# A change to a kernel

A Trainium2 kernel in raw Bass. Each change is traced through the code before it is run; then its result is given, and at the end why.

## The inputs

From the reference program:

~~~python
D_MODEL = 1024
BATCH = 1
SEQ = 1024
DEPTH = 2
SC_GROUPS = 8
SC_GROUP_DIM = 64
SC_WIDTH = SC_GROUPS * SC_GROUP_DIM
CONV_WIDTH = 3
ATT_HEADS = 8
HEAD_DIM = 64
IDX_HEADS = 4
IDX_DIM = 64
TOPK_MAX = 256
Q_BLOCK = 128
ROT_DIM = HEAD_DIM // 4
ROPE_THETA = 500000.0
IDX_SCALE = (IDX_HEADS * IDX_DIM) ** -0.5
ATT_SCALE = HEAD_DIM ** -0.5
SG_GROUPS = 8
SG_GROUP_DIM = 64
SG_WIDTH = SG_GROUPS * SG_GROUP_DIM
SG_CHUNK = 128
GLA_HEADS = 4
GLA_DK = 64
GLA_DV = 128
GLA_RANK = 16
GLA_CHUNK = 64
GATE_NORMALIZER = 16.0
D_FF = 2816
EPS = 1e-6
LN_EPS = 1e-5
N_EVEN = (DEPTH + 1) // 2
N_ODD = DEPTH // 2
EVEN_SIZES = (3 * SC_WIDTH, ATT_HEADS * HEAD_DIM, HEAD_DIM, HEAD_DIM, IDX_HEADS * IDX_DIM, IDX_DIM, IDX_HEADS)
EVEN_COLS = int(sum(EVEN_SIZES))
EVEN_SPLIT = tuple(int(c) for c in np.cumsum(EVEN_SIZES)[:-1])
EVEN_MIX = SC_WIDTH + ATT_HEADS * HEAD_DIM
ODD_COLS = int(sum(ODD_SIZES))
ODD_SPLIT = tuple(int(c) for c in np.cumsum(ODD_SIZES)[:-1])
def setup_inputs(seed: int = 0) -> dict:
    key = jax.random.key(seed)
    ks = iter(jax.random.split(key, 32))
    def nrm(shape, scale):
        return jax.random.normal(next(ks), shape, jnp.float32) * scale
    def gain(shape):
        return 1.0 + nrm(shape, 0.1)
    x = nrm((BATCH, SEQ, D_MODEL), 1.0)
    offsets = jax.random.randint(next(ks), (BATCH, 1), 0, 1024, dtype=jnp.int32)
    positions = jnp.arange(SEQ, dtype=jnp.int32)[None, :] + offsets
    return {
        'x': x,
        'positions': positions,
        'ev_norm': gain((N_EVEN, D_MODEL)),
        'ev_w_in': nrm((N_EVEN, D_MODEL, EVEN_COLS), D_MODEL ** -0.5),
        'sc_conv_w': nrm((N_EVEN, CONV_WIDTH, SC_WIDTH), CONV_WIDTH ** -0.5),
        'q_norm': gain((N_EVEN, HEAD_DIM)),
        'k_norm': gain((N_EVEN, HEAD_DIM)),
        'ev_w_out': nrm((N_EVEN, EVEN_MIX, D_MODEL), EVEN_MIX ** -0.5),
        'od_norm': gain((N_ODD, D_MODEL)),
        'od_w_in': nrm((N_ODD, D_MODEL, ODD_COLS), D_MODEL ** -0.5),
        'sg_ln_g': gain((N_ODD, SG_WIDTH)),
        'sg_ln_b': nrm((N_ODD, SG_WIDTH), 0.1),
        'sg_w': nrm((N_ODD, SG_GROUPS, SG_CHUNK, SG_CHUNK), SG_CHUNK ** -0.5),
        'sg_b': gain((N_ODD, SG_GROUPS, SG_CHUNK)),
        'gla_w_gate': nrm((N_ODD, GLA_RANK, GLA_HEADS * GLA_DK), GLA_RANK ** -0.5),
        'gla_b_gate': nrm((N_ODD, GLA_HEADS * GLA_DK), 0.1),
        'gla_o_norm': gain((N_ODD, GLA_DV)),
        'od_w_out': nrm((N_ODD, ODD_MIX, D_MODEL), ODD_MIX ** -0.5),
        'ffn_norm': gain((DEPTH, D_MODEL)),
        'ffn_w_up': nrm((DEPTH, D_MODEL, 2 * D_FF), D_MODEL ** -0.5),
        'ffn_conv_w': nrm((DEPTH, CONV_WIDTH, 2 * D_FF), CONV_WIDTH ** -0.5),
        'ffn_conv_b': nrm((DEPTH, 2 * D_FF), 0.01),
        'ffn_w_down': nrm((DEPTH, D_FF, D_MODEL), D_FF ** -0.5),
    }
def setup_inputs(seed=0):
    import zlib
    import numpy as np
    out = dict(_drawn_inputs(seed))
    spreads = {}
    factors = {'q_norm': 5.163, 'k_norm': 4.957, 'gla_b_gate': 4.522, 'ffn_conv_b': 6.054}
    for name, (base, spread) in spreads.items():
        noise = np.random.default_rng([zlib.crc32(name.encode()), seed]).standard_normal(out[name].shape)
        drawn = base * np.exp(spread * noise) if base else spread * noise
        out[name] = __import__('jax').numpy.asarray(drawn.astype(out[name].dtype))
    for name, factor in factors.items():
        out[name] = (out[name] * factor).astype(out[name].dtype)
    return out
~~~

## The kernel

This version passes the check below. Parts that the changes do not touch are left out, as marked.

~~~python
from contextlib import ExitStack
import concourse.bass as bass
from concourse import mybir
F32 = mybir.dt.float32
F16 = mybir.dt.float16
I32 = mybir.dt.int32
U8 = mybir.dt.uint8
ALU = mybir.AluOpType
ACT = mybir.ActivationFunctionType
AX_X = mybir.AxisListType.X
P = 128
D = 1024
T = 1024
KT = D // P
NB = T // P
# ... lines 16 to 33 left out
GH, DK, DV, RANK, GC = 4, 64, 128, 16, 64
NCH = T // GC
LEVELS = 6
# ... lines 37 to 63 left out
def build(nc, t, out):
    ctx = ExitStack()
    with ctx:
# ... lines 67 to 73 left out
        xT = sb("xT", [P, KT, T])
        h_hi = sb("h_hi", [P, KT, T], F16)
        h_lo = sb("h_lo", [P, KT, T], F16)
        stage = sb("stage", [P, 2, 1024])
        w_scaled = sb("w_scaled", [P, 1024])
        work = sb("work", [P, 4, T])
        stat = sb("stat", [P, 2, T])
# ... lines 81 to 110 left out
        q_st = view(0, [HEADS, T], F16)
        iq_st = view(4096, [IH, T], F16)
        iq_and_keys = view(4096, [IH + 4, T], F16)
        key_rows = view(6144, [4, T], F16)
# ... lines 115 to 141 left out
        mix_hi = view(13344, [KT, T], F16)
        mix_lo = view(17440, [KT, T], F16)
        att = view(21536, [2, T])
# ... lines 145 to 171 left out
        hid_hi = Rows([view(4608 + 512 * k, [T], F16) for k in range(6)])
        hid_lo = Rows([view(7680 if k == 0 else 1536 + 512 * k, [T], F16) for k in range(6)])
# ... lines 174 to 184 left out
        q_f, k_f = view(0, [2, T]), view(2048, [2, T])
        o_f = view(0, [GH, T])
        wmT = view(8192, [SG_GROUPS, P])
        ln_g, ln_b = view(9216, [SG]), view(9728, [SG])
        cum = [view(9216, [T]), view(20512, [T])]
        sg_bias = view(10240, [4, P])
        sg_rows = stat[:, 1, :].rearrange("p (g s) -> p g s", s=P)
        r01, r23 = view(10752, [2, T]), view(21536, [2, T])
# ... lines 193 to 199 left out
        scaled_parts = view(13344 + 2048, [2, 2, T], F16)
# ... lines 201 to 204 left out
        qb = [view(19488, [T]), view(8192, [T])]
# ... lines 206 to 209 left out
        level_mask = sb("level_mask", [P, LEVELS + 1, P], mybir.dt.uint8)
# ... lines 211 to 250 left out
        mask_step, MASK_STEPS = sem("mask_step"), 4 + 2 * LEVELS
# ... lines 252 to 275 left out
        lv_diff, lv_exp, lv_ready, lv_done, lv_taken = (sem("lv_diff"), sem("lv_exp"), sem("lv_ready"), sem("lv_done"),
# ... lines 277 to 401 left out
        def late_half(row, lv):
            size = GC >> lv
            return row.rearrange("p (n c) -> p n c", c=size)[:, :, size // 2:]
# ... lines 405 to 414 left out
        def doubled(par):
            apart = IK0 - K0
            keys = tm[:, par, IK0 + HD - 2 * apart:IK0 + HD].rearrange("p (a c) -> p a c", a=2)[:, :, apart - HD:]
            return keys.unsqueeze(2).broadcast_to([P, 2, 2, HD])
# ... lines 419 to 555 left out
        def _(pool):
# ... lines 557 to 579 left out
            rs(G.tensor_tensor(ang[:, 1, :].rearrange("p (b i) -> p b i", i=8), freq.unsqueeze(1).broadcast_to([P, NB, 8]),
                               ang[:, 0, 0:NB].unsqueeze(2).broadcast_to([P, NB, 8]), ALU.mult))
# ... lines 582 to 631 left out
            def norm_lows(n, m0=0, m1=2 * KT):
                for m in range(m0, m1):
                    hf, k = divmod(m, KT)
# ... lines 635 to 661 left out
                G.tensor_tensor(sums[:, 0, :], sums_a[:, 0, :], gate[:, 0, :], ALU.subtract).then_inc(su_sum, 1)
                pool.wait_ge(su_sum, X0 + 4 * j + 3)
                G.tensor_tensor(sums[:, 1, :], gate[:, 1, :], sums[:, 0, :], ALU.subtract).then_inc(su_sum, 1)
                G.tensor_tensor(lo[:, A11:A12 + 1, :], gate, hi[:, A11:A12 + 1, :], ALU.subtract).then_inc(su_read, 1)
            def su_low_sums(layer, p):
                nk = tiles_of(p)
                sums_a = w_scaled[:, 0:2 * nk * P].rearrange("p (s c) -> p s c", s=2)
                hi, lo = set_parts(layer, p)
                pool.wait_ge(su_hi, hi_count(layer, p))
                pool.wait_ge(su_sum, X0 + 4 * cross_of(layer, p) + 4)
                G.tensor_tensor(lo[:, S1:S3 + 1, :], sums_a, hi[:, S1:S3 + 1, :], ALU.subtract)
                G.tensor_tensor(lo[:, S2:S4 + 1, :], sums_b(nk), hi[:, S2:S4 + 1, :], ALU.subtract).then_inc(su_split, 1)
            def first_low(layer, u):
                hi, lo = (a[su_of(layer, FIRST) % 2][4][:, 2 * u:2 * u + 2, :].rearrange("p b c -> p (b c)") for a in (set_hi, set_lo))
                if u == 0:
                    pool.wait_ge(gate_high, GATE_HIGH0 + layer + 1)
                else:
                    pool.wait_ge(su_hi, hi_count(layer, FIRST))
                G.tensor_tensor(lo, raw_of(FIRST, u), hi, ALU.subtract).then_inc((gate_low, su_read)[u], 1)
            def second_low(layer, u):
                hi, lo = (a[su_of(layer, SECOND) % 2][4][:, 2 * u:2 * u + 2, :].rearrange("p b c -> p (b c)") for a in (set_hi, set_lo))
                pool.wait_ge(su_hi, hi_count(layer, SECOND) - 1 + u)
                G.tensor_tensor(lo, raw_of(SECOND, u), hi, ALU.subtract).then_inc((su_read, su_read_up)[u], 1)
            def top_low(layer, i, n_hi, op):
                pool.wait_ge(t_hi, X0 + 4 * layer + n_hi)
                src = plain_h[:, (8, 0, 12)[op]:(8, 0, 12)[op] + 4, :]
                G.tensor_tensor(top_lo[:, op], src, top_hi[:, op], ALU.subtract).then_inc(t_low, 1)
            def split_woven(down_words):
                for n, (kind, i) in enumerate(WOVEN, unit0["down0c_and_tm"]):
                    s, u = n % 2, i % 2
                    if (kind, i) == ("tm", 0):
                        pool.wait_ge(prod_done, 7 * cross_of(1, 0))
                        pool.wait_ge(cross_step, 5 * cross_of(1, 0))
                        pool.dma_start(sg_rows, t["sg_w"][0].rearrange("g t s -> t g s")).then_inc(odd_landed, 16)
                        pool.dma_start(ln_g, t["sg_ln_g"][0].partition_broadcast(P)).then_inc(odd_landed, 16)
                        pool.dma_start(ln_b, t["sg_ln_b"][0].partition_broadcast(P)).then_inc(odd_landed, 16)
                        sgb = t["sg_b"][0].rearrange("(i g) t -> g i t", g=2)
                        for g in range(2):
                            pool.dma_start(sg_bias[HD * g:HD * (g + 1)], sgb[g].partition_broadcast(HD)).then_inc(odd_landed, 16)
                        pool.dma_start(w_gate[0:RANK], t["gla_w_gate"][0]).then_inc(odd_landed, 16)
                        pool.dma_start(gl_w.rearrange("p (k m) -> p k m", m=RANK),
                                       od_w.rearrange("(k p) c -> p k c", p=P)[:, :, GL0:GL0 + RANK]).then_inc(odd_landed, 16)
                    if kind == "tm":
                        split(n, s, stage[:, s, :], w_scaled[:], otw_hi[:, i, :], otw_lo[:, i, :], hi_by_act=i in TM_HIGH_BY_ACT)
                    else:
                        words = down_words if kind == "down" else KT * P
                        late = kind == "down" and i >= 6
                        hi, lo = (tail_hi[u], tail_lo[u]) if late else (w_hi[:, u, 0:words], w_lo[:, u, 0:words])
                        ring = None if late else ring0["down0c"] + (i if kind == "down" else 6 + i)
                        split(n, s, stage[:, s, 0:words], w_scaled[:, 0:words], hi, lo, ring)
            def ffn_split(layer):
                split_up(layer)
                norm_lows(1 + 2 * layer, 0, KT)
                first_low(layer, 0)
                norm_lows(1 + 2 * layer, KT, 2 * KT)
                first_low(layer, 1)
                second_low(layer, 0)
                second_low(layer, 1)
# ... lines 720 to 725 stand in the diff
                su_low_sums(layer, 1)
                for p in range(2, NI):
                    su_first(layer, p)
                    su_second(layer, p)
                    if p != LAST_DOWN + 1:
                        su_low_sums(layer, p)
                nf = GROUPS[-1][1]
                pool.wait_ge(su_split, cross_of(layer, NI - 1) + 1)
                pool.wait_ge(prod_done, 7 * (cross_of(layer, LAST_DOWN) + 1))
                if layer == 0:
                    split_woven(nf * P)
                    return
                for m in range(KT):
                    split_ring(unit0["down1c"] + m, m, nf * P, ring0["down1c"] + m)
            for i, k in enumerate(TW_BY_POOL):
                pool.wait_ge(x_landed[k], 32)
                if i:
                    pool.wait_ge(tw_split_pool, i)
                nc.gpsimd.tensor_scalar(w_scaled[:, 0:EV_TM], tw_raw[k], W_SCALE, 1.0, ALU.mult, ALU.mult).then_inc(w_parts, 2)
                pool.wait_ge(w_parts, 2 * i + 2)
                pool.wait_ge(tw_hi_made, k + 1)
                nc.gpsimd.tensor_tensor(tw_lo[:, k, :], w_scaled[:, 0:EV_TM], tw_hi[:, k, :], ALU.subtract).then_inc(tw_split_pool, 1)
            pool.wait_ge(gain_landed, 32)
            nc.gpsimd.tensor_copy(qk_gain[:, 0:HEADS * HD].rearrange("p (h d) -> p h d", d=HD),
                                  qk_raw[:, 0:HD].unsqueeze(1).broadcast_to([P, HEADS, HD])).then_inc(gain_made, 1)
            nc.gpsimd.tensor_copy(qk_gain[:, HEADS * HD:], qk_raw[:, HD:2 * HD]).then_inc(gain_made, 1)
            pool.sem_inc(w_parts, 16 - 2 * len(TW_BY_POOL))
            pool.wait_ge(tw_split_pool, len(TW_BY_POOL))
            pool.sem_inc(w_split, len(TW_BY_POOL))
            norm_lows(0)
            split_section("ev_sc", 6, 2, peeled=6)
            split_section("ev_out_a", 2, 4, words=lambda u: EARLY_KS * P)
            for b in range(2, NB):
                c, L = SEARCH.index(b), P * (b + 1)
                s, value, capped = score[b], srch[:, S_BACK, c:c + 1], work[:, b % 2, :]
                pool.wait_ge(ranked, b - 1)
                nc.gpsimd.tensor_scalar(s, s, value, -PENALTY, ALU.is_le, ALU.mult).then_inc(pick_step, 1)
                pool.wait_ge(pick_step, 2 * (b - 2) + 1)
                nc.gpsimd.tensor_tensor(s, s, capped[:, 0:L], ALU.add).then_inc(pick_step, 1)
                pool.wait_ge(pick_step, 2 * (b - 2) + 2)
                nc.gpsimd.tensor_tensor(s[:, 1:L], s[:, 1:L], capped[:, 0:L - 1], ALU.subtract).then_inc(picked, 1)
            split_section("ev_out", 2, 3, words=lambda u: (KT - EARLY_KS) * P)
            split_tail("ev_out", 6, (KT - EARLY_KS) * P)
            ffn_split(0)
            split_section("od_r_b", 2, 1, peeled=2)
            pool.wait_ge(wm_copied, 2)
            nc.gpsimd.affine_select(out=wmT, in_=wmT, compare_op=ALU.is_ge, fill=0.0, base=0,
                                    pattern=[[0, SG_GROUPS], [1, P]], channel_multiplier=-1).then_inc(wm_ready, 1)
            pool.wait_ge(odd_landed, 16 * 7)
            pool.wait_ge(w_split, unit0["od_r_b"] + 2)
            hi2, lo2 = gl_hi.rearrange("p k m -> p (k m)"), gl_lo.rearrange("p k m -> p (k m)")
            nc.gpsimd.tensor_scalar(w_scaled[:, 0:P], gl_w, W_SCALE, 1.0, ALU.mult, ALU.mult).then_inc(gl_parts, 1)
            nc.gpsimd.tensor_scalar(hi2, gl_w, W_SCALE, 1.0, ALU.mult, ALU.mult).then_inc(gl_parts, 1)
            pool.wait_ge(gl_parts, 2)
            nc.gpsimd.tensor_tensor(lo2, w_scaled[:, 0:P], hi2, ALU.subtract).then_inc(gl_split, 1)
            pool.wait_ge(gl_split, 1)
            for name in ("od_u", "od_kq"):
                split_section(name, 2, 2)
            for j in range(6):
                n, s = unit0["od_out_a"] + j, j % 2
                if j == 0:
                    pool.wait_ge(sg_step, 4)
                    pool.wait_ge(z_done, 2)
                if j == 2:
                    pool.wait_ge(cum_ready, 2)
                    for p in range(2):
                        pool.wait_ge(kq_copied, 3 + p)
                        nc.gpsimd.tensor_tensor(kq_prod[:, p, :], k_f[:, p, :], q_f[:, p, :], ALU.mult).then_inc(prod_ready, 1)
# ... lines 794 to 799 stand in the diff
            split_tail("od_out_b", 4, 4 * P)
            ffn_split(1)
        @block.tensor
        def _(pe):
            mm, tr = nc.tensor.matmul, nc.tensor.transpose
            pe.wait_ge(consts_made, 3)
            tr(ps[:, 6, 0:NB], pos_f[0:NB, :], ident[0:NB, 0:NB]).then_inc(pos_turned, 1)
            for b in range(NB):
                pe.wait_ge(x_landed[b], 16)
                for g in range(2):
                    n = 2 * b + g
                    if n >= 4:
                        pe.wait_ge(x_evict, n - 3)
                    for j in range(4):
                        k = 4 * g + j
                        last = tr(ps[:, n % 4, j * P:(j + 1) * P], x_tok[:, b, k * P:(k + 1) * P], ident[:])
                    last.then_inc(x_turned, 1)
            pe.wait_ge(vec_landed, 16 * 6)
            tr(ps[:, 5, 0:NVEC], vrows[0:NVEC, :], ident[0:NVEC, 0:NVEC]).then_inc(vec_turned, 1)
            def spread(n, hf):
                pe.wait_ge(rstd_ready, 2 * n + hf if n else 1)
                for j in range(4):
                    b = 4 * hf + j
                    last = tr(ps[:, 7 - hf, j * P:(j + 1) * P], rms8[:, b:b + 1].broadcast_to([P, P]), ident[:])
                last.then_inc(rstd_spread, 1)
            def norm_sums(n, hf):
                blocks = range(4 * hf, 4 * hf + 4)
                pe.wait_ge(sq_added, sq_base(n) + 8 + 2 * hf)
                for b in blocks:
                    last = mm(ps[:, 6, b:b + 1], ssq[:, b * P:(b + 1) * P], ones[:, 0:1], start=True, stop=True)
                last.then_inc(ssq_summed, 1)
            def wait_tile(n, hf, k):
                upto = [low_by_pool(n, k) for m in range(hf) for k in range(KT)] + [low_by_pool(n, j) for j in range(k + 1)]
                before = h_parts(n - 1, 1) if n else (0, 0)
                if low_by_pool(n, k):
                    pe.wait_ge(h_ready_pool, before[1] + upto.count(True))
                else:
                    pe.wait_ge(h_ready, before[0] + upto.count(False))
            def wait_half(n, hf):
                by_dve, by_pool = h_parts(n, hf)
                if by_pool:
                    pe.wait_ge(h_ready_pool, by_pool)
                pe.wait_ge(h_ready, by_dve)
            def first_two_units(n):
                for hf in range(2):
                    for k in range(KT):
                        wait_tile(n, hf, k)
                        for slot in range(2):
                            wh = k_of(w_hi[:, slot, :], 8)[:, k, :]
                            wl = k_of(w_lo[:, slot, :], 8)[:, k, :]
                            for pss, (w, a) in enumerate(((wh, h_hi), (wh, h_lo), (wl, h_hi))):
                                last = mm(pair(slot)[:, hf * HALF:(hf + 1) * HALF], w, a[:, k, hf * HALF:(hf + 1) * HALF],
                                          start=(k == 0 and pss == 0), stop=(k == KT - 1 and pss == 2))
                            if hf == 1 and k == KT - 1:
                                last.then_inc(unit_done, 1)
                        if hf == 0 and k == 2:
                            norm_sums(n, 1)
# ... lines 857 to 1023 left out
            def odd():
# ... lines 1025 to 1099 left out
                def chunk_updates(p):
                    pe.wait_ge(kk_copied, p + 1)
                    pe.wait_ge(kq_copied, 3 + p)
                    for c in range(2):
                        for b in range(NB - c):
                            for hh in range(2):
                                h = 2 * p + hh
                                last = mm(pair(2 * p + c)[DK * hh:DK * (hh + 1), b * P:(b + 1) * P],
                                          kk_tok[p][GC * c:GC * (c + 1), b, hh * DK:(hh + 1) * DK],
                                          gv[GC * c:GC * (c + 1), b, h * DV:(h + 1) * DV], start=True, stop=True)
# ... lines 1110 to 1142 left out
                def half_unit(piece):
                    j, part = divmod(piece, 2)
# ... lines 1145 to 1161 left out
                for n in range(2 * LEVELS):
                    lv, p = divmod(n, 2)
# ... lines 1164 to 1168 left out
                    for hh in range(2):
                        r = slice(DK * hh, DK * (hh + 1))
                        for b in range(NB):
                            hi, lo = (scaled_parts[r, p, part, b * P:(b + 1) * P] for part in range(2))
                            for i, (left, right) in enumerate([(hi, hi), (hi, lo), (lo, hi)]):
                                last = mm(ps[:, 4 * p + hh, b * GC:(b + 1) * GC], left, late_half(right, lv), start=(i == 0), stop=(i == 2))
# ... lines 1175 to 1177 left out
                def out_block(h):
                    p, r = h // 2, slice(DK * (h % 2), DK * (h % 2 + 1))
                    dst = pair(HEAD_PAIR[h])
                    pe.wait_ge(lv_taken, 2 * LEVELS - 1 + p)
# ... lines 1182 to 1187 left out
                    for n in range(NCH):
                        c = slice(GC * (n % 2), GC * (n % 2 + 1))
                        last = mm(dst[c, n // 2 * P:(n // 2 + 1) * P], qb[p][r, n * GC:(n + 1) * GC], state[r, p, n, :],
# ... lines 1191 to 1314 left out
            for n in range(12):
                pe.wait_ge((a_cg, a_prod, a_f)[n % 3], 1)
                if n >= 4:
                    i0, g0 = divmod(n - 4, 3)
# ... lines 1319 to 1333 left out
            def scores(n):
                b, h = divmod(n, HEADS)
# ... lines 1336 to 1356 left out
            def weigh(n):
                b, h = divmod(n, HEADS)
# ... lines 1359 to 1368 left out
            for n in range(HEADS * NB):
                b, h = divmod(n, HEADS)
# ... lines 1371 to 1394 left out
        def _(act):
# ... lines 1396 to 1447 left out
            def high(n, m):
                hf, k = divmod(m, KT)
# ... lines 1450 to 1565 left out
            for bit in range(SEARCH_BITS):
                i, r = divmod(bit, 8)
# ... lines 1568 to 1588 left out
            for n in range(HEADS * NB + 1):
                b, h = divmod(n, HEADS)
# ... lines 1591 to 1594 left out
                if n >= 1:
                    b, h = divmod(n - 1, HEADS)
# ... lines 1597 to 1717 left out
            def odd():
# ... lines 1719 to 1756 left out
                def gate_exps(p):
                    act.wait_ge(dk_diff, p + 1)
                    A(work[:, 2 + p, :], work[:, 2 + p, :], ACT.Exp, scale=G).then_inc(dk_exp, 1)
                    if p == 0:
                        A(qb[0], cum[0], ACT.Exp, scale=G).then_inc(q_exp, 1)
                    A(chunk_decay[:, p, :], cum[p].rearrange("p (n c) -> p n c", c=GC)[:, :, GC - 1], ACT.Exp,
# ... lines 1763 to 1776 left out
                def level_exp(n):
                    act.wait_ge(lv_diff, n + 1)
                    A(work[:, n % 2, :], work[:, n % 2, :], ACT.Exp, scale=G).then_inc(lv_exp, 1)
                def level_high(n):
                    act.wait_ge(lv_ready, {1: 3, 2: 2}.get(n, n + 1))
# ... lines 1782 to 1798 left out
                A(qb[1], cum[1], ACT.Exp, scale=G).then_inc(q_exp, 1)
# ... lines 1800 to 1805 left out
                def take_rectangles(n):
                    lv, p = divmod(n, 2)
                    size = GC >> lv
# ... lines 1809 to 1812 left out
                    for s in range(P // size):
                        rows = slice(s * size, s * size + size // 2)
                        last = A(attn[rows, 2 * p:2 * p + 2, :, s * size + size // 2:(s + 1) * size],
                                 ps[rows, 4 * p:4 * p + 2, :].rearrange("p a (b c) -> p a b c", b=NB)
                                 [:, :, :, s * size // 2:(s + 1) * size // 2], ACT.Copy)
# ... lines 1818 to 1827 left out
                for n in range(2 * LEVELS):
                    if 0 < n and n + 2 < 2 * LEVELS:
# ... lines 1830 to 1832 left out
                    if n + 4 < 2 * LEVELS:
# ... lines 1834 to 1874 left out
        def _(dve):
# ... lines 1876 to 1894 left out
            for lv in range(1, LEVELS + 1):
                size = float(GC >> (lv - 1))
                ms(V.tensor_scalar(iota_t, iota_g, size / 2, None, ALU.is_ge))
                ms(V.scalar_tensor_tensor(out=level_mask[:, lv, :], in0=iota_g, scalar=size, in1=iota_t,
                                          op0=ALU.is_lt, op1=ALU.mult))
            for n in range(2 * NB):
                b, g = divmod(n, 2)
# ... lines 1902 to 1930 left out
            def norm(n, gain, name=None, pairs=None):
# ... lines 1932 to 1944 left out
                def low(m):
                    hf, k = divmod(m, KT)
# ... lines 1947 to 1957 left out
                for m in range(2 * KT):
                    hf, k = divmod(m, KT)
# ... lines 1960 to 2002 left out
            def tm_rotate(b):
# ... lines 2004 to 2013 left out
                st(V.tensor_tensor(heads, heads, rms9[:, b % 2, 0:9].unsqueeze(2).broadcast_to([P, 9, HD]), ALU.mult))
                st(V.tensor_tensor(cur[:, 0:n9], cur[:, 0:n9], qk_gain[:], ALU.mult))
                groups = [(Q0, 0, NH_NORM), (IQ0, NH_NORM, IH + 1)]
                for c0, r0, nh in groups:
                    g = cur[:, c0:c0 + nh * HD].rearrange("p (h d) -> p h d", d=HD)
                    ra, rb = rot_a[:, r0:r0 + nh, :], rot_b[:, r0:r0 + nh, :]
                    def tab(r, lo, hi):
                        return r[:, b:b + 1, lo:hi].broadcast_to([P, nh, hi - lo])
# ... lines 2022 to 2182 left out
            def rank(b):
# ... lines 2184 to 2187 left out
                V.tensor_tensor_scan(work[:, b % 2, 0:L], equal_row[:, 0:L], srch[:, S_COUNT, c:c + 1].broadcast_to([P, L]),
# ... lines 2189 to 2197 left out
            def mixer_taps(i):
                tap = VEC_AT["sc_conv"]
                dve.wait_ge(a_tap, i + 1)
                for j in (1, 0):
                    s = 2 - j
                    V.scalar_tensor_tensor(out=work[:, 2, s:], in0=work[:, 1, 0:T - s],
# ... lines 2204 to 2216 left out
            def mixer_part(bit):
                if bit >= EARLY_BIT:
                    add_early(bit - EARLY_BIT)
                i, r = divmod(bit, 8)
# ... lines 2221 to 2231 left out
            def output(b):
# ... lines 2233 to 2236 left out
                V.tensor_tensor(o_tok[:].rearrange("p (h d) -> p h d", d=HD), ps[:, 6, :].rearrange("p (h d) -> p h d", d=HD),
                                sums[:, b % 2, :].unsqueeze(2).broadcast_to([P, HEADS, HD]), ALU.mult).then_inc(o_ready, 1)
            def attend():
                for n in range(HEADS * NB + 2):
                    b, h = divmod(n, HEADS)
                    if n < HEADS * NB:
# ... lines 2243 to 2246 left out
                        if n >= 2:
                            dve.wait_ge(p_turned, head_tiles[divmod(n - 2, HEADS)][-1] + 1)
                        V.tensor_tensor_reduce(att[:, h % 2, 0:L], pair(h % 2)[:, 0:L], score[b][:], -ATT_SCALE,
                                               -CAUSAL_FILL, ALU.add, ALU.min, low2[:, h % 2:h % 2 + 1]).then_inc(masked_max, 1)
                    if n >= 2:
                        b1, h1 = divmod(n - 2, HEADS)
# ... lines 2253 to 2286 left out
            def ffn(layer):
# ... lines 2288 to 2310 left out
                def conv(f, taps=None):
                    for g in taps or ((0, 1) if f < 3 else (1, 0)):
# ... lines 2313 to 2315 left out
                        for j in (1, 0):
                            t0, tap = 2 - j, f + (2 * j + g) * FT
                            V.scalar_tensor_tensor(out=acc[:, t0:], in0=y[:, 0:T - t0], scalar=fvec[:, layer, tap:tap + 1],
# ... lines 2319 to 2346 left out
                def chain_begin(f):
                    hidden(f)
                    if not blocked(f):
                        return
                    sums(f, T2 if f % 2 else T1)
                def chain_end(f):
                    at = 4 * bank_set(f)
                    x, z, y, v = (ps[:, at + b, :] for b in range(4))
                    if not blocked(f):
                        dve.wait_ge(hid_hi_done, hid_high_at[layer, f, "all"])
                        V.tensor_tensor(hid_lo.rows[f - LAST], pair(2 * bank_set(f) + 1), hid_hi.rows[f - LAST],
                                        ALU.subtract).then_inc(hid_done, 1)
                    elif f % 2:
                        low(f, B21, ps[:, at + 2:at + 4, :], two=True)
                        dve.wait_ge(hid_hi_done, hid_high_at[layer, f, T2])
                        dve.wait_ge(low_made, low_at(layer, f, B21))
                        sums(f, T3)
                        low(f, T2, z)
                        dve.wait_ge(t_sum, t_at(layer, f, T3))
                        dve.wait_ge(low_made, low_at(layer, f, T2))
                        sums(f, T4)
                        low(f, T3, v)
                        low(f, T4, z, last=True)
                    elif not late(f):
                        low(f, B11, y)
                        dve.wait_ge(kept, kept_at(layer, f, T1))
                        low(f, T1, v, last=True)
                def late_low(f):
                    low(f, B11, work[:, 0, :].rearrange("p (a c) -> p a c", a=2), last=True, two=True)
                def add_tiles(p, u):
                    _, g, i = ITEMS[p]
                    j, m = cross_of(layer, p), 2 * i + u
                    dve.wait_ge(cross_step, 5 * j + (C12, C21)[u])
                    dve.wait_ge(prod_done, 7 * j + (P2, P4)[u])
                    V.scalar_tensor_tensor(out=xT[:, m, :], in0=pair(2 * bank_of(p) + u), scalar=W_UNSCALE, in1=xT[:, m, :],
                                           op0=ALU.mult, op1=ALU.add).then_inc(x_added, 1)
                def split_sums(p):
                    nk = tiles_of(p)
                    sums_a = w_scaled[:, 0:2 * nk * P].rearrange("p (s c) -> p s c", s=2)
                    hi, lo = set_parts(layer, p)
                    dve.wait_ge(su_hi, hi_count(layer, p))
                    dve.wait_ge(su_sum, X0 + 4 * cross_of(layer, p) + 4)
                    dve.wait_ge(su_read, X0 + su_of(layer, p) + 1)
                    V.tensor_tensor(lo[:, S1:S3 + 1, :], sums_a, hi[:, S1:S3 + 1, :], ALU.subtract)
                    V.tensor_tensor(lo[:, S2:S4 + 1, :], sums_b(nk), hi[:, S2:S4 + 1, :], ALU.subtract).then_inc(su_split, 1)
                def top_low_fourth():
                    dve.wait_ge(t_hi, X0 + 4 * layer + 4)
                    dve.wait_ge(t_low, X0 + 3 * layer + 2)
                    V.tensor_tensor(b_of(h_lo, 0, 1), n21, b_of(h_hi, 0, 1), ALU.subtract).then_inc(t_low, 1)
                top_sum(0)
                conv(0)
                top_sum(1)
                chain_begin(0)
                top_sum(2)
                top_sum(3)
                chain_end(0)
                dve.wait_ge(t_hi, X0 + 4 * layer + 2)
# ... lines 2404 to 2410 stand in the diff
                    f, before = tile_of(p), tile_of(p - 1)
                    short_after_up = f is None and before is not None and tiles_of(p) == 2
                    if f is not None and late(f - 1):
                        late_low(f - 1)
                    cross(p, U2)
                    if p == 0:
                        top_low_fourth()
                    if short_after_up:
                        conv(before, (0,))
                    elif before is not None:
                        chain_begin(before)
                    cross(p, U3)
                    cross(p, C22)
                    if short_after_up:
                        chain_begin(before)
                    if before is not None:
                        chain_end(before)
                    if p == LAST_DOWN:
                        split_sums(p + 1)
                    cross(p, C21)
                    if f is None:
                        add_tiles(p, 1)
                    cross(p, C12)
                    if f is None:
                        add_tiles(p, 0)
                    elif p + 1 < NI and tiles_of(p + 1) == 2:
                        conv(f, (1,))
                    else:
                        conv(f)
                chain_begin(FT - 1)
                chain_end(FT - 1)
                residual(f"down{layer}c", 2 if layer == 0 else None, 2 * bank_set(FT - 2))
            def odd():
                last_pair = 2 * bank_set(FT - 2)
                norm(2, VEC_AT["od_norm"], "down0c", (last_pair, last_pair + 1))
                def tm(b, par, b1):
                    row = vv[:, bass.ds(b, 1), :].rearrange("p a c -> p (a c)")
                    dve.wait_ge(otm_gelu, b1)
                    V.tensor_scalar(vstat[:, 1, bass.ds(b, 1)], vstat[:, 0, bass.ds(b, 1)], 1.0 / SG, None,
                                    ALU.mult).then_inc(ln_step, 1)
                    dve.wait_ge(ln_step, b1 * 2 - 1)
                    V.tensor_scalar(row, row, vstat[:, 1, bass.ds(b, 1)], None, ALU.subtract).then_inc(ln_step, 1)
                with dve.Fori(0, 4) as i:
                    tm(i * 2, 0, i * 2 + 1)
                    tm(i * 2 + 1, 1, i * 2 + 2)
                dve.wait_ge(ln_rms, 1)
                V.reciprocal(vstat[:, 3, :], vstat[:, 3, :]).then_inc(ln_step, 1)
                dve.wait_ge(ln_step, 2 * NB + 1)
                dve.wait_ge(odd_landed, 16 * 7)
                for b in range(NB):
                    V.scalar_tensor_tensor(out=vv[:, b, :], in0=vv[:, b, :], scalar=vstat[:, 3, b:b + 1], in1=ln_g,
                                           op0=ALU.mult, op1=ALU.mult).then_inc(ln_step, 1)
                    dve.wait_ge(ln_step, 2 * NB + 2 + b)
                    V.tensor_tensor(vv[:, b, :], vv[:, b, :], ln_b, ALU.add).then_inc(vv_ready, 1)
                dve.wait_ge(wm_turned, 2)
                V.memset(keep, 1.0).then_inc(keep_step, 1)
                dve.wait_ge(keep_step, 1)
                V.memset(keep.rearrange("p (n c) -> p n c", c=GC)[:, :, 0:1], 0.0).then_inc(keep_step, 1)
                for p in range(2):
                    gb = vec[:, VEC_AT["gate_b"] + p:VEC_AT["gate_b"] + p + 1]
                    dve.wait_ge(z_done, p + 1)
                    V.tensor_scalar(cum[p], pair(2 + p), gb, 0.0, ALU.add, ALU.min).then_inc(z_abs, 1)
                dve.wait_ge(keep_step, 2)
                for p in range(2):
                    dve.wait_ge(z_exp, 3 * p + 3)
                    V.tensor_tensor(cum[p], cum[p], work[:, 2 + p, :], ALU.subtract).then_inc(cum_step, 1)
                    dve.wait_ge(cum_step, p + 1)
                    V.tensor_tensor_scan(cum[p], keep, cum[p], 0.0, ALU.mult, ALU.add).then_inc(cum_ready, 1)
                    dve.wait_ge(cum_ready, p + 1)
                    c3 = cum[p].rearrange("p (n c) -> p n c", c=GC)
                    V.tensor_tensor(work[:, 2 + p, :].rearrange("p (n c) -> p n c", c=GC),
                                    c3[:, :, GC - 1:GC].broadcast_to([P, NCH, GC]), c3, ALU.subtract).then_inc(dk_diff, 1)
                for i in range(4):
# ... lines 2484 to 2486 left out
                    V.tensor_tensor(work[:, 1, :].rearrange("p (c t) -> p c t", t=P),
                                    pair(2 + i % 2).rearrange("p (c t) -> p c t", t=P),
                                    sg_bias[:, i, :].unsqueeze(1).broadcast_to([P, NB, P]), ALU.add).then_inc(sg_step, 1)
# ... lines 2490 to 2503 left out
                def take(n):
                    lv, p = divmod(n, 2)
                    size = GC >> lv
# ... lines 2507 to 2510 left out
                    V.copy_predicated(attn[:, 2 * p:2 * p + 2].rearrange("p h b (n c) -> p (h b) n c", c=size)[:, :, :, size // 2:],
                                      late_half(level_mask[:, lv + 1, :], lv).unsqueeze(1).broadcast_to([P, 2 * NB, P // size, size // 2]),
                                      ps[:, 4 * p:4 * p + 2, :].rearrange("p a (b n c) -> p (a b) n c", b=NB,
                                                                          c=size // 2)).then_inc(lv_taken, 1)
                def level_diff(n):
                    lv, p = divmod(n, 2)
                    size = GC >> lv
                    c3 = cum[p].rearrange("p (n c) -> p n c", c=size)
                    d3 = work[:, p, :].rearrange("p (n c) -> p n c", c=size)
                    ref = c3[:, :, size // 2 - 1:size // 2].broadcast_to([P, T // size, size // 2])
                    V.tensor_tensor(d3[:, :, 0:size // 2], ref, c3[:, :, 0:size // 2], ALU.subtract)
                    V.tensor_tensor(d3[:, :, size // 2:], c3[:, :, size // 2:], ref, ALU.subtract).then_inc(lv_diff, 1)
                def level_scale(n):
                    lv, p = divmod(n, 2)
                    size = GC >> lv
                    d3 = work[:, p, :].rearrange("p (n c) -> p n c", c=size)
                    w3 = work[:, 2 + p, :].rearrange("p (n c) -> p n c", c=size)
                    k3, q3 = (a[:, p, :].rearrange("p (n c) -> p n c", c=size) for a in (k_f, q_f))
                    dve.wait_ge(lv_exp, n + 1)
                    if n in (2, 3):
                        dve.wait_ge(lv_lo, n - 1)
                    V.tensor_tensor(w3[:, :, 0:size // 2], d3[:, :, 0:size // 2], k3[:, :, 0:size // 2], ALU.mult)
                    V.tensor_tensor(w3[:, :, size // 2:], d3[:, :, size // 2:], q3[:, :, size // 2:], ALU.mult).then_inc(lv_ready, 1)
                def level_low(n):
                    dve.wait_ge(lv_hi, n + 1)
                    V.tensor_tensor(scaled_parts[:, n % 2, 1, :], work[:, 2 + n % 2, :], scaled_parts[:, n % 2, 0, :],
                                    ALU.subtract).then_inc(lv_lo, 1)
                dve.wait_ge(sg_mix, 4)
                level_diff(0)
                level_diff(1)
                V.memset(head_sel[0:DK, 0:1], 1.0)
                V.memset(head_sel[DK:, 0:1], 0.0)
                V.memset(head_sel[0:DK, 1:2], 0.0)
                V.memset(head_sel[DK:, 1:2], 1.0).then_inc(prod_ready, 1)
                for p in range(2):
                    dve.wait_ge(dk_exp, p + 1)
                    dve.wait_ge(kq_copied, 1 + p)
                    V.tensor_tensor(work[:, 2 + p, :], work[:, 2 + p, :], k_f[:, p, :], ALU.mult).then_inc(kk_ready, 1)
                def scale_q(p):
                    dve.wait_ge(q_exp, p + 1)
                    dve.wait_ge(kq_copied, 3 + p)
                    V.tensor_tensor(qb[p], qb[p], q_f[:, p, :], ALU.mult).then_inc(qb_ready, 1)
                scale_q(0)
                dve.wait_ge(kk_turned, 1)
                level_scale(0)
                dve.wait_ge(lv_ready, 1)
                level_diff(2)
                level_low(0)
                level_scale(2)
                states(0)
                dve.wait_ge(kk_turned, 2)
                dve.wait_ge(kq_copied, 4)
                level_scale(1)
                dve.wait_ge(lv_ready, 3)
                level_diff(3)
                states(1)
                level_low(1)
                def add_half(j):
                    dve.wait_ge(unit_done, ring0["od_out_a"] + j + 1)
                    V.scalar_tensor_tensor(out=xT[:, 2 + j, :], in0=pair(1 + 2 * (j % 2)), scalar=W_UNSCALE, in1=xT[:, 2 + j, :],
                                           op0=ALU.mult, op1=ALU.add).then_inc(half_added, 1)
                for n in range(2 * LEVELS):
                    if 0 < n and n + 2 < 2 * LEVELS:
                        level_scale(n + 2)
                    if n >= 2 and n % 2 == 0:
                        add_half(n // 2 - 1)
                    if n >= RECT_STEPS:
# ... lines 2578 to 2586 stand in the diff
                dve.wait_ge(half_added, HALF0 + 6)
                def scale_out(h):
                    dve.wait_ge(go_rms, h + 1)
                    V.reciprocal(gla_rms[:, h, :], gla_rms[:, h, :]).then_inc(go_step, 1)
                    dve.wait_ge(go_step, h + 1)
                    V.tensor_tensor(work[:, h, :].rearrange("p (b v) -> p b v", v=DV),
                                    pair(HEAD_PAIR[h]).rearrange("p (b v) -> p b v", v=DV),
                                    gla_rms[:, h, :].unsqueeze(2).broadcast_to([P, NB, DV]), ALU.mult).then_inc(go_scaled, 1)
                def gate_out(h):
                    dve.wait_ge(go_silu, GH)
                    dve.wait_ge(go_turned, h + 1)
                    V.scalar_tensor_tensor(out=o_f[:, h, :], in0=pair(HEAD_PAIR[h]), scalar=vec[:, VEC_AT["o_norm"]:VEC_AT["o_norm"] + 1],
                                           in1=(r01, r23)[h // 2][:, h % 2, :], op0=ALU.mult,
                                           op1=ALU.mult).then_inc(go_f, 1)
                def low_out(h):
                    dve.wait_ge(go_hi, h + 1)
                    dve.wait_ge(go_done, 2 * (h // 2) + 2)
                    V.tensor_tensor(mix_lo[:, 4 + h, :], o_f[:, h, :], mix_hi[:, 4 + h, :], ALU.subtract).then_inc(go_mix, 1)
                scale_out(0)
                scale_out(1)
                gate_out(0)
                scale_out(2)
                gate_out(1)
                low_out(0)
                scale_out(3)
                gate_out(2)
                low_out(1)
                gate_out(3)
                low_out(2)
                low_out(3)
                V.memset(ssq, 0.0).then_inc(mask_ready, 1)
                dve.wait_ge(mask_ready, NB + 2)
                residual("od_out", 3, 1, -1)
            ffn(0)
            odd()
            ffn(1)
            def turned_out(t0, t1):
                for t in range(t0, t1, 2):
                    b, g = TURNS_OUT[t]
                    dve.wait_ge(out_turned, t + 1)
                    V.tensor_copy(out_tok[:, b, g * HALF:(g + 1) * HALF], ps[:, 4 + t % 4 if t < 12 else t - 12, :]).then_inc(out_dve, 1)
            last_pair = 2 * bank_set(FT - 2)
            add_tile_half("down1c", last_pair, 0, 0)
            add_tile_half("down1c", last_pair + 1, 1, 0)
            turned_out(1, 5)
            add_tile_half("down1c", last_pair, 0, 1)
            turned_out(5, 9)
            add_tile_half("down1c", last_pair + 1, 1, 1)
            turned_out(9, 16)
_INS = ['x', 'positions', 'ev_norm', 'ev_w_in', 'sc_conv_w', 'q_norm', 'k_norm', 'ev_w_out', 'od_norm', 'od_w_in',
        'sg_ln_g', 'sg_ln_b', 'sg_w', 'sg_b', 'gla_w_gate', 'gla_b_gate', 'gla_o_norm', 'od_w_out', 'ffn_norm',
        'ffn_w_up', 'ffn_conv_w', 'ffn_conv_b', 'ffn_w_down']
def program(nc, inputs):
    arrays, t = {}, {}
    for name in _INS:
        a = inputs[name]
        arrays[f"in_{name}_dram"] = a
        t[name] = nc.dram_tensor(f"in_{name}_dram", a.shape, mybir.dt.from_np(a.dtype), kind="ExternalInput").ap()
    out = nc.dram_tensor("out_dram", (1, T, D), F32, kind="ExternalOutput").ap()
# ... lines 2646 to 2655 left out
~~~

## The check

Each version is built for the chip and then run in the instruction-level simulator with its race detector on. The run must end, and the outputs must be finite and agree with the reference within bounds. A version can fail by a data race, a semaphore race, a deadlock, NaN or inf, wrong values, a read of memory that it has not written, or a refusal by the build. The simulator fills memory that was never written with NaN and refuses most reads of bytes that still belong to an earlier tile. The race detector takes semaphore waits and drains, with what follows from them, as order. Queue order serves between TensorE's matmuls and transposes, except in the row-tile case below; on another engine it does not order a compute instruction's write after an earlier compute instruction's read, whatever the distance. It also counts as data races, when nothing orders them, two engines on one PSUM bank and 32-partition quadrant, reads included; two matmuls from different row tiles of one tiling mode into one bank and quadrant; and two Pool instructions in which different Q7 cores both read or both write the same 16 partitions, the cores being counted from each operand's start partition. A wait on an engine's compute instruction covers its earlier compute instructions. Most reads of SBUF or PSUM bytes last written under another tensor's name are refused, padding included.

## Change 1, to the kernel above

~~~diff
--- before.py
+++ after.py
@@ -720,6 +720,7 @@
                 su_first(layer, 0)
                 su_second(layer, 0)
                 top_low(layer, 1, 1, 1)
+                su_low_sums(layer, 0)
                 top_low(layer, 2, 3, 2)
                 su_first(layer, 1)
                 su_second(layer, 1)
@@ -794,6 +795,16 @@
                     pool.wait_ge(unit_done, ring0["od_out_a"])
                     pool.wait_ge(state_step, 1)
                 split(n, s, stage[:, s, 0:4 * P], w_scaled[:, 0:4 * P], half_hi[j], half_lo[j])
+            for n in range(4, 2 * LEVELS):
+                lv, p = divmod(n, 2)
+                size = GC >> lv
+                c3 = cum[p].rearrange("p (n c) -> p n c", c=size)
+                d3 = work[:, p, :].rearrange("p (n c) -> p n c", c=size)
+                ref = c3[:, :, size // 2 - 1:size // 2].broadcast_to([P, T // size, size // 2])
+                pool.wait_ge(lv_ready, n - 1)
+                pool.wait_ge(lv_diff, n)
+                nc.gpsimd.tensor_tensor(d3[:, :, 0:size // 2], ref, c3[:, :, 0:size // 2], ALU.subtract)
+                nc.gpsimd.tensor_tensor(d3[:, :, size // 2:], c3[:, :, size // 2:], ref, ALU.subtract).then_inc(lv_diff, 1)
             pool.wait_ge(lv_taken, 2 * LEVELS)
             split_section("od_out", 2, 1, peeled=2)
             split_section("od_out_b", 2, 2, words=lambda u: 4 * P)
@@ -2404,7 +2415,6 @@
                 V.tensor_tensor(top_lo[:, 0], n12, top_hi[:, 0], ALU.subtract).then_inc(t_made, 1)
                 conv(1)
                 chain_begin(1)
-                split_sums(0)
                 chain_end(1)
                 conv(2)
                 for p in range(NI):
@@ -2578,9 +2588,6 @@
                         take(n)
                     if n == 2 * LEVELS - 2:
                         scale_q(1)
-                    if n + 4 < 2 * LEVELS:
-                        dve.wait_ge(lv_ready, n + 3)
-                        level_diff(n + 4)
                     if n + 2 < 2 * LEVELS:
                         level_low(n + 2)
                 add_half(5)
~~~

### Trace

1. Hunks in order.
 - `ffn_split` (Pool): adds `su_low_sums(layer, 0)` between `top_low(layer, 1, 1, 1)` and `top_low(layer, 2, 3, 2)`; touches `w_scaled`, `sums_b`, set parts hi/lo S1..S4, and `su_hi`, `su_sum`, `su_split`.
 - Pool, after the six `od_out_a` splits: loop n = 4..11 writing `work[:, n%2]` from `cum[p]`; waits `lv_ready`, `lv_diff`; increments `lv_diff`.
 - DVE `ffn`: drops `split_sums(0)`.
 - DVE level loop: drops `wait_ge(lv_ready, n + 3)` and `level_diff(n + 4)`.

2. Hunk 1, values. `su_low_sums` waits `su_hi >= hi_count(layer, p)` and `su_sum >= X0 + 4*cross_of + 4`, then makes the same two subtractions as `split_sums`, and increments `su_split` once. The removed DVE call incremented it once as well, so the totals at `pool.wait_ge(su_split, cross_of(layer, NI - 1) + 1)` are unchanged. Slices and operands are SBUF ones that Pool already uses for p = 1.

3. Does the missing `su_read` wait matter? `split_sums` also waited `su_read >= X0 + su_of(layer, p) + 1`. Its printed increments are in Pool code: the A11:A12 subtraction of `su_second`, `first_low` and `second_low`. It ordered DVE after Pool. On Pool, the A11..A12 write and the S1..S4 writes are different slots. Inputs made by Pool are covered by the `su_sum` value 4j+4, an explicit completion wait, so Q7 skew does not enter for them.

4. `w_scaled` reuse: `su_first(layer, 1)` rewrites the sums that `su_low_sums(0)` read. The order must come from a wait, because Pool program order is not one for a write after a read. The head of `su_first` is left out. Before the change it had to wait for DVE's read of the same bytes, whose signal is `su_split`; the new reader increments the same semaphore to the same value. The order therefore carries over.

5. Can the new place block? Pool now waits for the p = 0 sum highs before it makes `t_low` number 2, which `top_low_fourth` waits for with `X0 + 3 * layer + 2`. On DVE the fourth top low comes after `cross(0, U2)`. The p = 0 highs need the sums from Pool's own `su_first` and `su_second`, which are issued earlier. A cycle would need ACT to put those highs behind work that depends on the second `t_low`. ACT's order is left out; nothing printed makes such a cycle. This is residual uncertainty, not a finding.

6. Which waits left DVE with `split_sums(0)`? `su_hi`, `su_sum`, `su_read`. The next DVE operations, `chain_end(1)` and `conv(2)`, have their own waits on `hid_hi_done`, `low_made`, `t_sum` and `kept`; no printed line there touches `w_scaled` or the sets.

7. Hunk 2, `lv_ready` values. DVE scale order is 0, 2, 1, then n+2 in the loop: scale(0) gives 1, scale(2) 2, scale(1) 3, scale(3) 4, scale(4) 5, scale(11) 12. Pool n = 4 overwrites `work[:, 0]`, last read by scale(2) at 2; it waits 3. n = 5 needs scale(3) at 4 and waits 4. n = 7 needs scale(5) at 6 and waits 6. n = 11 needs scale(9) at 10 and waits 10. Every overwrite follows its reader. ACT's in-place exp of the old contents precedes that scale through `lv_exp`.

8. `lv_diff` values. DVE's diffs 0 to 3 give 4. Pool n = 4 waits 4, then gives 5; n = 11 waits 11, gives 12. ACT's `level_exp(n)` waits n+1. Can a Pool increment meet a wait meant for DVE? No: Pool's first increment follows value 4, so values 1..4 come from DVE alone and 5..12 from Pool alone. The two Pool instructions per step write disjoint halves, all operands start at partition 0, and the increment on the second covers the first. No semaphore race.

9. Shapes: n = 4 has lv 2, size 16, halves of 8, ref `[P, 64, 8]`; n = 11 has lv 5, size 2, halves of 1, ref `[P, 512, 1]`. `work` and `cum` are SBUF and fp32. A Pool tensor_tensor is legal here; the Trainium skill, under "GPSIMD Engine Reference", bars PSUM.

10. `cum` lifetime. Both scans signal `cum_ready`, and Pool waited for 2 at j == 2. `cum[0]` covers words 9216..10239 and `cum[1]` 20512..21535. `qb[1]` is 8192..9215 and `r23` starts at 21536: adjacent but disjoint. Pool's last read leads to `lv_diff` 12, exp(11), scale(11) and `lv_taken` 12, so users after the levels are behind it.

11. The removed DVE wait `lv_ready >= n + 3` could have protected more than the diff. Case: scale(4), in trip 2, writes `work[:, 2]`, which low(2), in trip 0, reads; the explicit `lv_lo` wait exists only for n in (2, 3). The Trainium skill ("VectorE: DVE Perf Modes") warns that its DRAIN is no fence, so a wait must be found. In trip 1, `level_low(3)` waits `lv_hi >= 4`; ACT's `level_high(3)` waits `lv_ready >= 4`, the completion of scale(3), issued after low(2). Scale(4) is issued after that. Closed.

12. The middle and end: scale(8) in trip 6 against low(6) in trip 4; low(7) in trip 5 waits `lv_hi >= 8`, hence `lv_ready` 8 = scale(7), issued after low(6). Scale(11) in trip 9: low(10) in trip 8 waits 11, hence scale(10), after low(9). In general `level_low(n + 2)` gives in each trip the coverage that the removed `lv_ready >= n + 3` gave. For trip 0 the prologue's `dve.wait_ge(lv_ready, 3)` stands. Any order that `take(n)` drew from the removed wait is kept by the same chain.

13. Deadlock in the levels? Diff(4) now stands behind all six `od_out_a` splits. Their printed waits are `sg_step` 4, `z_done` 2, then at j == 2 `cum_ready` 2, `kq_copied` 4, `unit_done` of the section start, and `state_step` 1 from work DVE starts before its loop. `half_hi[j]` and `half_lo[j]` have six entries, so no half unit must free one. Whether the default split waits for ACT is in left-out lines; ACT highs are asked for by `hi_by_act=`, which this call does not give. So the splits finish without progress of DVE's level loop.

14. Running on: Pool diff(4) needs 3, exp(4), DVE trip 2 scale(4) gives 5, Pool diff(6) needs 5. Diff(5) needs scale(3) in trip 1, which needs DVE's diff(3) and, through `lv_lo`, low(1), both issued before the loop. `add_half(0)` in trip 2 needs a unit whose weights Pool already split. Diff(11) needs 10 from trip 7, and scale(11) is in trip 9. No cycle. The later `lv_taken` wait was already there.

15. Weighing: no printed line gives a fault. The riskiest new access is Pool's write of `work[:, n % 2]` against DVE's scale read, closed by `pool.wait_ge(lv_ready, n - 1)`; the DVE write after read of `work[:, 2 + p]` is closed through `lv_hi`. What remains is ACT's unseen order around the p = 0 highs. The forecast is a pass.

Verdict before the run: it passes the check (chance of passing: 79 in 100).

### Result

The version passed the check. It also gave the right result on a Trainium2 chip.

## Why change 1 passed

A near version failed with a semaphore race:

~~~text
SemaphoreRace: Pool (I-1923) increments semaphore 238:lv_diff from 4 to 5 and is not ordered after Activation (I-16512)'s wait for it >= 4, which can be met by DVE (I-20805) (incremented it to 4) and also by this update: on hardware the wait may pass after either.
~~~

From that version to this one:

~~~diff
--- before.py
+++ after.py
@@ -721,4 +721,5 @@
                 su_second(layer, 0)
                 top_low(layer, 1, 1, 1)
+                su_low_sums(layer, 0)
                 top_low(layer, 2, 3, 2)
                 su_first(layer, 1)
@@ -802,4 +803,5 @@
                 ref = c3[:, :, size // 2 - 1:size // 2].broadcast_to([P, T // size, size // 2])
                 pool.wait_ge(lv_ready, n - 1)
+                pool.wait_ge(lv_diff, n)
                 nc.gpsimd.tensor_tensor(d3[:, :, 0:size // 2], ref, c3[:, :, 0:size // 2], ALU.subtract)
                 nc.gpsimd.tensor_tensor(d3[:, :, size // 2:], c3[:, :, size // 2:], ref, ALU.subtract).then_inc(lv_diff, 1)
@@ -2414,5 +2416,4 @@
                 conv(1)
                 chain_begin(1)
-                split_sums(0)
                 chain_end(1)
                 conv(2)
~~~

The easiest place to break is the handover of `lv_diff` from DVE to Pool. DVE's `level_diff(0)` to `level_diff(3)` raise it to 4, and ACT's `level_exp(3)` waits for 4.

Both `level_diff(3)` and Pool's n = 4 step are released by the same event, `lv_ready` at 3: DVE through `dve.wait_ge(lv_ready, 3)`, Pool through `pool.wait_ge(lv_ready, n - 1)`. Without more, Pool's increment and DVE's fourth are unordered, and ACT's wait for 4 could be met by Pool's while `work[:, 1]` still lacks its difference.

The near version's message says this: Pool's increment from 4 to 5 is not ordered after Activation's wait for `>= 4`, which DVE's or Pool's update can meet. Of the lines that differ, `pool.wait_ge(lv_diff, n)` is the only one that touches `lv_diff`; the others move the p = 0 low sums from DVE to Pool. At n = 4 it holds Pool until DVE's four increments have landed, so values 1 to 4 are DVE's alone. At n = 5 and later, `lv_ready` at n - 1 already follows `lv_exp` for the steps up to n - 2, so every ACT wait for DVE's values has passed.

The deciding rule, that a wait must not be open to another engine's unordered increment, comes from the message. The dropped `lv_ready` wait on DVE is replaced by the chain `level_low` → `lv_hi` → `lv_ready`.

The trace in hindsight. The forecast was right. Step 8 decided it: values 1 to 4 come from DVE alone because Pool waits for 4 first. Steps 11 and 12, on the dropped DVE wait, recount correctly: scale(4) in trip 2 stands behind `level_high(3)`'s wait for 4, and scale(11) in trip 9 behind `lv_ready` 11. Steps 4, 5 and 13 rested on left-out lines: the head of `su_first`, ACT's order for the p = 0 highs, and the waits inside `split`. The run settles these doubts for the simulator, and the separate chip run gave the right result.

To carry over. When part of a counted series of increments moves to another engine, check that the new engine's first increment waits for the old engine's last value or comes after every wait for the old engine's values, since a shared upstream event releasing both does not order them.
